# A change to a kernel

A Trainium2 kernel in raw Bass. Each change is traced through the code before it is run; then its result is given, and at the end why.

## The inputs

From the reference program:

~~~python
D_MODEL = 1024
BATCH = 1
SEQ = 256
DEPTH = 1
CHUNK = 64
PLE_DIM = 256
RMS_EPS = 1e-6
LN_EPS = 1e-5
SGU_HEADS = 8
SGU_HEAD_DIM = 128
SGU_WIDTH = SGU_HEADS * SGU_HEAD_DIM
SGU_LEN = 128
SSM_HEADS = 16
SSM_HEAD_DIM = 64
SSM_INNER = SSM_HEADS * SSM_HEAD_DIM
SSM_GROUPS = 4
SSM_STATE = 128
SSM_CONV = 4
SSD_CHUNK = 128
SSM_CONV_DIM = SSM_INNER + 2 * SSM_GROUPS * SSM_STATE
N_EXPERTS = 32
TOP_K = 4
D_FF_EXPERT = 1024
SWIGLU_LIMIT = 7.0
SWIGLU_ALPHA = 1.702
MOE_BLOCK = 256
OFF_U = 0
OFF_V = OFF_U + SGU_WIDTH
OFF_Z = OFF_V + SGU_WIDTH
OFF_XBC = OFF_Z + SSM_INNER
OFF_DT = OFF_XBC + SSM_CONV_DIM
OFF_GA = OFF_DT + SSM_HEADS
OFF_GB = OFF_GA + D_MODEL
IN_PROJ_DIM = OFF_GB + D_MODEL
kernel_name = "hybrid_sgu_ssd_moe_streaming_block"
_drawn_inputs = setup_inputs
def setup_inputs(seed: int = 0) -> dict:
    key = jax.random.key(seed)
    ks = iter(jax.random.split(key, 40))
    def nrm(shape, scale):
        return jax.random.normal(next(ks), shape, jnp.float32) * scale
    def gain(shape):
        return 1.0 + nrm(shape, 0.05)
    L = DEPTH
    dt0 = jnp.exp(jax.random.uniform(next(ks), (L, SSM_HEADS), jnp.float32)
                  * (math.log(0.1) - math.log(0.001)) + math.log(0.001))
    dt_bias = dt0 + jnp.log(-jnp.expm1(-dt0))
    a_log = jnp.log(jax.random.uniform(next(ks), (L, SSM_HEADS), jnp.float32, 1.0, 16.0))
    return {
        "x": nrm((BATCH, SEQ, D_MODEL), 1.0),
        "p": nrm((L, BATCH, SEQ, PLE_DIM), 1.0),
        "mix_norm": gain((L, D_MODEL)),
        "w_in": nrm((L, D_MODEL, IN_PROJ_DIM), D_MODEL ** -0.5),
        "sgu_ln_g": gain((L, SGU_WIDTH)),
        "sgu_ln_b": nrm((L, SGU_WIDTH), 0.02),
        "sgu_w": nrm((L, SGU_HEADS, SGU_LEN, SGU_LEN), SGU_LEN ** -0.5),
        "sgu_b": 1.0 + nrm((L, SGU_HEADS, SGU_LEN), 0.1),
        "conv_w": nrm((L, SSM_CONV, SSM_CONV_DIM), SSM_CONV ** -0.5),
        "conv_b": nrm((L, SSM_CONV_DIM), 0.02),
        "dt_bias": dt_bias,
        "a_log": a_log,
        "d_skip": 1.0 + nrm((L, SSM_HEADS), 0.1),
        "ssm_norm": gain((L, SSM_INNER)),
        "w_branch_a": nrm((L, SGU_WIDTH, D_MODEL), SGU_WIDTH ** -0.5),
        "w_branch_b": nrm((L, SSM_INNER, D_MODEL), SSM_INNER ** -0.5),
        "w_out": nrm((L, D_MODEL, D_MODEL), D_MODEL ** -0.5),
        "ffn_norm": gain((L, D_MODEL)),
        "w_router": nrm((L, D_MODEL, N_EXPERTS), D_MODEL ** -0.5),
        "b_router": nrm((L, N_EXPERTS), 0.01),
        "w1": nrm((L, N_EXPERTS, D_MODEL, 2 * D_FF_EXPERT), D_MODEL ** -0.5),
        "b1": nrm((L, N_EXPERTS, 2 * D_FF_EXPERT), 0.01),
        "w2": nrm((L, N_EXPERTS, D_FF_EXPERT, D_MODEL), D_FF_EXPERT ** -0.5),
        "b2": nrm((L, N_EXPERTS, D_MODEL), 0.01),
        "ple_norm": gain((L, D_MODEL)),
        "w_ple_gate": nrm((L, D_MODEL, D_MODEL), D_MODEL ** -0.5),
        "w_ple_proj": nrm((L, PLE_DIM, D_MODEL), PLE_DIM ** -0.5),
        "final_norm": gain((D_MODEL,)),
    }
def setup_inputs(seed=0):
    import zlib
    import numpy as np
    out = dict(_drawn_inputs(seed))
    spreads = {}
    factors = {'sgu_ln_b': 3.396, 'b1': 8.0, 'b2': 8.0, 'ple_norm': 7.762}
    for name, (base, spread) in spreads.items():
        noise = np.random.default_rng([zlib.crc32(name.encode()), seed]).standard_normal(out[name].shape)
        drawn = base * np.exp(spread * noise) if base else spread * noise
        out[name] = __import__('jax').numpy.asarray(drawn.astype(out[name].dtype))
    for name, factor in factors.items():
        out[name] = (out[name] * factor).astype(out[name].dtype)
    return out
~~~

## The kernel

This version passes the check below. Parts that the changes do not touch are left out, as marked.

~~~python
from contextlib import ExitStack
import concourse.bass as bass
from concourse import mybir
FP32 = mybir.dt.float32
FP32R = mybir.dt.float32r
I32 = mybir.dt.int32
ALU = mybir.AluOpType
ACT = mybir.ActivationFunctionType
AX = mybir.AxisListType
P = 128
D = 1024
TOKENS = 256
TT = TOKENS // P
KT = D // P
W = 512
HALVES = D // W
CHUNK = 64
SGU_HEADS = 8
HEADS = 16
HEAD_DIM = 64
GROUPS = 4
HPG = HEADS // GROUPS
# ... lines 23 to 29 left out
F = 1024
# ... lines 31 to 48 left out
HALF = KT * TOKENS
NATURAL = ("v", "u", "z", "ga", "gb", "wa", "wb", "wo", "pg")
WEIGHTS = [("xbc", b, j) for b in range(4) for j in range(2)]
WEIGHTS += [(n, b, kh) for n in NATURAL for b in range(2) for kh in range(2)]
HALF_OF = {name: i for i, name in enumerate(WEIGHTS)}
NB = 4
FIRST_WA = HALF_OF["wa", 0, 0]
SPLIT = HALF_OF["pg", 0, 0]
def unit_order():
    two = [(a, b) for a in range(TT) for b in range(2)]
    nat = lambda n: [(n, b, t) for b in range(HALVES) for t in range(TT)]
# ... lines 60 to 73 stand in the diff
    u += nat("ga") + [("yaT", t, h) for t, h in two] + nat("gb")
    u += [("wa", 0, t) for t in range(TT)] + [("ybT", t, h) for t, h in two] + [("wa", 1, t) for t in range(TT)]
    u += nat("wb")
    u += [("pT",)] + [("pp", 0, t) for t in range(TT)]
    u += [("mT", t, h) for t, h in two] + [("pp", 1, 0)] + nat("wo")
# ... lines 79 to 82 left out
UNIT = {name: i for i, name in enumerate(UNITS)}
BANKS = 8
ROWS = {"ple": 0, "sgu_b": 8, "conv_b": 16, "conv_w": 32, "ffn": 32 + TAPS * CONV_TILES}
NROWS = ROWS["ffn"] + KT
XBC_HALVES = 8
def build(nc, x_in, p_in, mix_norm, w_in, sgu_ln_g, sgu_ln_b, sgu_w, sgu_b, conv_w, conv_b, dt_bias,
# ... lines 89 to 91 left out
    with ctx:
        def sb(name, shape, dt=FP32):
            return ctx.enter_context(nc.sbuf_tensor(name, shape, dt))
        def sem(name):
            return ctx.enter_context(nc.semaphore(name))
        def alias(name, at, shape, dt=FP32R):
            with ExitStack() as inner:
                if at:
                    inner.enter_context(nc.sbuf_tensor(f"below_{name}", [P, at // 4], FP32))
                return inner.enter_context(nc.sbuf_tensor(name, shape, dt))
        X_AT, HT_AT = 0, TT * D * 4
        BLK_AT = HT_AT + KT * TOKENS * 4
        RING_AT = BLK_AT + NB * HALF * 4
        CHUNK_BYTES = 2 * F * 4
        XBC_AT = RING_AT + RING * CHUNK_BYTES
        GB_AT = XBC_AT + CONV_TILES * TOKENS * 4 + 4 * TT * D * 4
        esel = alias("esel", XBC_AT + 3712 * 4, [P, P])
        b1_pair = alias("b1_pair", GB_AT + D * 4, [P, D])
        a_hi = alias("a_hi", X_AT, [P, KT, TOKENS])
        a_lo = alias("a_lo", HT_AT, [P, KT, TOKENS])
        b_hi = alias("b_hi", RING_AT + 6 * CHUNK_BYTES, [P, KT, TOKENS])
        b_lo = alias("b_lo", RING_AT + 7 * CHUNK_BYTES, [P, KT, TOKENS])
        blk_hi1 = alias("blk_hi1", RING_AT, [P, NB, HALF])
        blk_hi2 = alias("blk_hi2", RING_AT + 8 * CHUNK_BYTES, [P, NB, HALF])
        blk_lo = alias("blk_lo", BLK_AT, [P, NB, HALF])
# ... lines 117 to 124 stand in the diff
        wring = sb("wring", [P, RING, 2 * F])
        xbcT = sb("xbcT", [P, CONV_TILES, TOKENS])
        vz = sb("vz", [P, 2, TT * D])
        u = sb("u", [P, TT, D])
        ga = sb("ga", [P, TT, D])
        gb = sb("gb", [P, TT, D])
        ident = sb("ident", [P, P])
        upper = sb("upper", [P, P])
# ... lines 133 to 142 left out
        alog = sb("alog", [P, HEADS])
        dskip = sb("dskip", [P, HEADS])
        ssq = sb("ssq", [P, TT])
        rstd = sb("rstd", [P, TT])
        rstd1 = sb("rstd1", [P, TT])
        table_out = sb("table_out", [P, 8])
        ssq1 = sb("ssq1", [P, TT, HALVES])
        part1 = sb("part1", [P, TT])
        ssq2 = sb("ssq2", [P, TT, HALVES])
        rstd2 = sb("rstd2", [P, TT])
        ssq3 = sb("ssq3", [P, TT, 3])
# ... lines 154 to 159 stand in the diff
        dtx = sb("dtx", [P, 6, TT, HEADS])
        dt = sb("dt", [P, TT, HEADS])
        adt = sb("adt", [P, TT, HEADS])
        acs = sb("acs", [P, TT, 2, HEADS])
        edec = sb("edec", [P, TT, 2, HEADS])
        n_extra = sb("n_extra", [1, 1], I32)
        ids = sb("ids", [1, OVF], I32)
        def chunk(i, a=0, n=2 * F):
            return wring[:, i, a:a + n]
        v, z = (vz[:, i, :].rearrange("p (t n) -> p t n", t=TT) for i in range(2))
        def pair(ap):
            return ap.rearrange("p a n -> p (a n)")
        slots = [pair(wring[:, 0:2, :]), pair(wring[:, 2:4, :]), pair(wring[:, 4:6, :]), pair(vz[:, :, :]),
                 pair(wring[:, 8:10, :]), pair(blk[:, 0:2, :]), pair(wring[:, 10:12, :]), pair(blk[:, 2:4, :]),
                 pair(wring[:, 6:8, :])]
        bnat = chunk(4, 0, 512).rearrange("p (g n) -> p g n", g=GROUPS)
# ... lines 176 to 181 stand in the diff
        xdt = chunk(8).rearrange("p (c n) -> p c n", c=TT)
        xs = chunk(9).rearrange("p (c n) -> p c n", c=TT)
        ln_g, ln_b = chunk(10, 0, D), chunk(10, D, D)
        sgu_nat = chunk(11, 0, D).rearrange("p (g s) -> p g s", g=SGU_HEADS)
        sgu_wT = chunk(11, D, D).rearrange("p (g s) -> p g s", g=SGU_HEADS)
# ... lines 187 to 248 left out
        wdt_high = sem("wdt_high")
        wdt_low = sem("wdt_low")
# ... lines 251 to 266 left out
        consts = sem("consts")
# ... lines 268 to 278 left out
        sig_done = sem("sig_done")
        dt_neg = sem("dt_neg")
        dt_exp = sem("dt_exp")
        dt_one = sem("dt_one")
# ... lines 283 to 288 stand in the diff
        decay_done = sem("decay_done")
        v_var = sem("v_var")
        v_rstd = sem("v_rstd")
        v_done = sem("v_done")
# ... lines 293 to 349 left out
        def bank_of(name):
            return banks[UNIT[name] % BANKS]
        def wait_filled(eng, name):
            i = UNIT[name]
            eng.wait_ge(filled[i % BANKS], i // BANKS + 1)
        def wait_empty(eng, name):
            i = UNIT[name]
            if i >= BANKS:
                eng.wait_ge(drained[i % BANKS], i // BANKS)
        def wait_taken(eng, *names):
            for name in names:
                i = UNIT[name]
                eng.wait_ge(drained[i % BANKS], i // BANKS + 1)
        def all_of(kind):
            return [n for n in UNITS if n[0] == kind]
        def full(name):
            return filled[UNIT[name] % BANKS]
        def empty(name):
            return drained[UNIT[name] % BANKS]
        def weights_used(eng, i):
            kind, b, part = WEIGHTS[i]
            if kind == "xbc":
                wait_filled(eng, (kind, b, part))
# ... lines 373 to 386 left out
        def bcast(ap, shape):
            return ap.to_broadcast(shape)
        block = ctx.enter_context(nc.Block())
        @block.sync
        def _(sp):
            def load_half(i):
                kind, b, part = WEIGHTS[i]
# ... lines 394 to 403 left out
                sp.dma_start(dst, src).then_inc(blk_loaded[i % NB], 16)
            def load(dst, src, done):
                sp.dma_start(dst, src).then_inc(done, 16)
# ... lines 407 to 427 left out
            load(sgu_nat, sgu_w[0].rearrange("g t s -> t g s"), sguw_loaded)
            load(ln_g, vec(sgu_ln_g), ln_loaded)
            load(ln_b, vec(sgu_ln_b), ln_loaded)
# ... lines 431 to 434 left out
                r = (c - W1C) * RW2 * P
                return w2[0, e, r:r + RW2 * P, :].rearrange("(p k) n -> p (k n)", k=RW2)
            def load_chunk(g):
                sp.dma_start(slots[g % NSLOT], chunk_src(g // NCH, g % NCH)).then_inc(loaded[g % NSLOT], 16)
# ... lines 439 to 444 stand in the diff
                    load(p_nat, p_in[0, 0].rearrange("(t p) n -> p t n", p=P), p_loaded)
                if i in (FIRST_WA + 1, FIRST_WA + 3):
                    load_chunk((i - FIRST_WA) // 2)
                if i == FIRST_WA + NB + 1:
                    sp.wait_ge(y_done, TT)
                    load_chunk(2)
                if i == HALF_OF["wb", 0, 0]:
                    sp.wait_ge(yssq_done, TT)
                    load(wpp, w_ple_proj[0].rearrange("(k p) n -> p k n", p=P), wpp_loaded)
                if i == HALF_OF["wb", 1, 0]:
                    wait_filled(sp, ("ybT", 1, 1))
# ... lines 456 to 458 left out
            sp.wait_ge(merged, 4)
# ... lines 460 to 462 left out
            wait_filled(sp, ("wo", 0, 1))
            load_chunk(4)
            load_chunk(5)
            sp.wait_ge(b1_low, 2)
            load(b2_all, b2[0], b2_loaded)
            wait_filled(sp, ("wo", 1, 1))
            for g in range(6, NSLOT):
                load_chunk(g)
            for g in range(NSLOT, 2 * NCH):
                sp.wait_ge(chunk_used, g - NSLOT + 1)
                load_chunk(g)
            with sp.Fori(0, (E - 2) // GROUP) as i:
                for r in range(GROUP):
                    for c in range(NCH):
                        g = NCH * (2 + r) + c
                        slot = g % NSLOT
                        sp.wait_ge(chunk_used, NCH * GROUP * i + (g - NSLOT + 1))
                        sp.dma_start(slots[slot], chunk_src(GROUP * i + (2 + r), c)).then_inc(loaded[slot], 16)
            for b in range(HALVES):
                sp.wait_ge(chunk_used, NCH * E - NSLOT + b + 1)
# ... lines 483 to 485 left out
            sp.wait_ge(chunk_used, NCH * E - NSLOT + 5)
            load(fnorm, final_norm.partition_broadcast(P), fnorm_loaded)
            sp.wait_ge(extra_done, 1)
            n = sp.value_load(n_extra[0:1, 0:1], min_val=0, max_val=OVF - 1)
            with sp.If(n > 0):
                sp.wait_ge(ovf_dve, 5)
                with sp.Fori(0, n) as q:
                    e = sp.value_load(ids[0:1, bass.ds(q, 1)], min_val=0, max_val=E - 1)
                    for c in range(NCH):
                        sp.wait_ge(chunk_used, NCH * q + (NCH * E + max(0, c - 3)))
                        sp.dma_start(slots[OVF_SLOTS[c]], chunk_src(e, c)).then_inc(ovf_loaded[c], 16)
            for t in range(TT):
                sp.wait_ge(out_ready, t + 1)
                if t:
                    sp.wait_ge(half_ready, 1)
                sp.dma_start(out[0, t * P:(t + 1) * P, :], xn[:, t, :]).then_inc(stored, 16)
            sp.wait_ge(stored, 16 * TT)
        @block.gpsimd
        def _(pool):
# ... lines 505 to 515 left out
            nc.gpsimd.affine_select(out=upper[:], in_=upper[:], compare_op=ALU.is_ge, fill=0.0, base=0,
                                    pattern=[[1, P]], channel_multiplier=-1)
            nc.gpsimd.affine_select(out=strict[:], in_=strict[:], compare_op=ALU.is_ge, fill=0.0, base=-1,
                                    pattern=[[1, P]], channel_multiplier=-1).then_inc(consts, 1)
            def subtract(dst, raw, hi, done):
                nc.gpsimd.tensor_tensor(dst, raw, hi.bitcast(FP32), ALU.subtract).then_inc(done, 1)
            for i in range(XBC_HALVES):
                for c in range(2):
                    pool.wait_ge(blk_high, rounded(i, c))
                    subtract(column_half(blk_lo[:, i % NB, :], c), column_half(blk[:, i % NB, :], c),
# ... lines 526 to 532 stand in the diff
                if i:
                    pool.wait_ge(b1_low, i)
                part = slice(r * E, (r + 1) * E)
                subtract(b1_pair[part, :], b1_raw[part, :], b1_pair[part, :], b1_low)
        @block.tensor
        def _(pe):
            mm = nc.tensor.matmul
            def transposes(name, parts):
                wait_empty(pe, name)
                bank = bank_of(name)
                for i, part in enumerate(parts):
                    k, m = part.shape
                    last = nc.tensor.transpose(bank[0:m, i * P:i * P + k], part, ident[0:k, 0:k])
                last.then_inc(full(name), 1)
            def dense(name, lhsT, rhs):
# ... lines 548 to 551 left out
                last.then_inc(full(name), 1)
            def three(out, lhs, rhs, start, stop):
                mm(out, lhs[1], rhs[0], start=start, stop=False)
                mm(out, lhs[0], rhs[0], start=False, stop=False)
                return mm(out, lhs[0], rhs[1], start=False, stop=stop)
            def natural(kind, hi, lo, blocks=range(HALVES), between=None):
                for b in blocks:
                    for t in range(TT):
                        wait_empty(pe, (kind, b, t))
                    for kh in range(2):
                        i = HALF_OF[kind, b, kh]
                        pe.wait_ge(nat_low, i - XBC_HALVES + 1)
                        for t in range(TT):
                            for kk in range(4):
                                k = 4 * kh + kk
                                cols = slice(t * P, (t + 1) * P)
                                last = three(bank_of((kind, b, t))[:, :], (hi[:, k, cols], lo[:, k, cols]),
                                             (high(i)[:, kk * W:(kk + 1) * W], blk_lo[:, i % NB, kk * W:(kk + 1) * W]),
                                             k == 0, k == KT - 1)
                            if kh == 1:
                                last.then_inc(full((kind, b, t)), 1)
                        if kh == 0:
                            last.then_inc(row_half_used, 1)
                            if between is not None:
                                between()
            pe.wait_ge(consts, 1)
# ... lines 578 to 586 left out
            for b in range(4):
                for j in range(2):
# ... lines 589 to 591 left out
                    for c in range(2):
# ... lines 593 to 596 left out
                        for k in range(KT):
                            mm(to, col(high(i), k), a_hi[:, k, :], start=(k == 0), stop=False)
                        pe.wait_ge(xbc_low, 2 * i + c + 1)
                        for k in range(KT):
                            mm(to, col(raw_lo, k), a_hi[:, k, :], start=False, stop=False)
                        if i == 0 and c == 0:
                            wait_taken(pe, *all_of("xT"))
                        for k in range(KT):
                            last = mm(to, col(high(i), k), a_lo[:, k, :], start=False, stop=(k == KT - 1))
                    last.then_inc(full(name), 1)
                    if i == 0:
# ... lines 608 to 621 stand in the diff
            pe.wait_ge(adt_done, 1)
            wait_empty(pe, ("acs",))
            for c in range(TT):
                mm(bank_of(("acs",))[:, c * 2 * HEADS:c * 2 * HEADS + HEADS], upper[:], adt[:, c, :], start=True, stop=True)
# ... lines 626 to 631 stand in the diff
                    transposes(("xs", c, h), [xbcT[:, 4 * h + i, c * P:(c + 1) * P] for i in range(4)])
            transposes(("bn",), [xbcT[:, B0 + g, 0:P] for g in range(GROUPS)])
            natural("u", a_hi, a_lo)
            for c in range(TT):
                name = ("cb", c)
                wait_empty(pe, name)
                for g in range(GROUPS):
                    last = mm(bank_of(name)[:, g * P:(g + 1) * P], xbcT[:, B0 + g, c * P:(c + 1) * P],
                              xbcT[:, C0 + g, c * P:(c + 1) * P], start=True, stop=True)
                last.then_inc(full(name), 1)
            pe.wait_ge(v_done, TT)
            wait_taken(pe, *all_of("sguw"))
            for c in range(TT):
                for h in range(2):
                    name = ("mix", c, h)
                    wait_empty(pe, name)
# ... lines 648 to 662 stand in the diff
            pe.wait_ge(xdt_done, 3)
            wait_taken(pe, ("bn",))
            for hf in range(2):
                name = ("state", hf)
                wait_empty(pe, name)
                for i in range(2):
                    g = 2 * hf + i
                    last = mm(bank_of(name)[:, i * GDIM:(i + 1) * GDIM], bnat[:, g, :], xdte[:, g * GDIM:(g + 1) * GDIM],
                              start=True, stop=True)
                last.then_inc(full(name), 1)
            def y_diag(c, hf):
                name = ("yd", c, hf)
                pe.wait_ge(decay_done, c * GROUPS + 2 * hf + 2)
# ... lines 676 to 680 left out
                last.then_inc(full(name), 1)
            def y_off(hf):
                name = ("yo", hf)
                wait_taken(pe, ("state", hf))
# ... lines 685 to 689 left out
                last.then_inc(full(name), 1)
# ... lines 691 to 747 left out
            logits(1, 1).then_inc(full(("logit",)), 1)
# ... lines 749 to 756 left out
            mm(rank[:, 2 * E:3 * E], ones[:], mask[:, 1, :], start=False, stop=True,
               skip_group_check=True).then_inc(full(name), 1)
# ... lines 759 to 859 left out
            with pe.If(n > 0):
# ... lines 861 to 865 left out
                mm(TB[0:E, 1:2], upper[0:E, 0:E], ecnt[:, 1:2], start=True, stop=True).then_inc(ovf_mm, 1)
# ... lines 867 to 877 left out
                mm(TB[0:1, 448:448 + OVF], row_id[:], onehot[0:E, E:E + OVF], start=True, stop=True).then_inc(ovf_mm, 1)
# ... lines 879 to 897 left out
            def gate(b, t, kh, to, at=0, n=W):
                pe.wait_ge(pg_low, 2 * b + kh + 1)
                pe.wait_ge(tail_low, TT * kh + t + 1)
                for k in range(4 * kh, 4 * kh + 4):
                    cols, tokens = slice(k * W + at, k * W + at + n), slice(t * P, (t + 1) * P)
# ... lines 903 to 918 left out
        def _(act):
            fn = nc.scalar.activation
            def split(i, parts=range(2)):
                act.wait_ge(blk_loaded[i % NB], 16 * (i // NB + 1))
                if i < XBC_HALVES:
                    for c in parts:
                        fn(column_half(high(i), c), column_half(blk[:, i % NB, :], c), ACT.Copy).then_inc(blk_high, 1)
                else:
                    fn(high(i), blk[:, i % NB, :], ACT.Copy).then_inc(blk_high, 1)
            act.wait_ge(consts, 1)
# ... lines 929 to 934 left out
            fn(rstd[:], ssq[:], ACT.Sqrt, bias=eps[:], scale=1.0 / D).then_inc(root_done, 1)
            def taps(b, j):
                name = ("xbc", b, j)
                wait_filled(act, name)
                for c in range(2):
                    ct = 4 * b + 2 * j + c
                    wcol = ROWS["conv_w"] + (TAPS - 1) * CONV_TILES + ct
                    last = fn(xbcT[:, ct, :], bank_of(name)[:, c * TOKENS:(c + 1) * TOKENS], ACT.Identity,
                              bias=paramT[:, ROWS["conv_b"] + ct:ROWS["conv_b"] + ct + 1], scale=paramT[:, wcol:wcol + 1])
# ... lines 944 to 949 left out
            def high_parts(kind, dst):
                for t in range(TT):
                    for h in range(2):
                        name = (kind, t, h)
                        wait_filled(act, name)
                        fn(dst[:, 4 * h:4 * h + 4, t * P:(t + 1) * P], seg4(bank_of(name)[:, :]),
                           ACT.Copy).then_inc(act_high, 1)
            split(0, [0])
            act.wait_ge(xn_done, 2 * TT)
            high_parts("xT", a_hi)
            split(0, [1])
            split(1)
# ... lines 962 to 968 stand in the diff
                if i:
                    split(i + 3)
# ... lines 971 to 976 stand in the diff
            fn(alog[:], alog[:], ACT.Exp)
            act.wait_ge(dt_one, 1)
            fn(dtx[:, 4], dtx[:, 3], ACT.Ln).then_inc(dt_ln, 1)
            def split_ahead(kind, b):
                for kh in range(2):
                    i = HALF_OF[kind, b, kh] + NB - 1
                    if i < SPLIT:
                        split(i)
            def natural(kind, func, dst):
                for b in range(HALVES):
                    if kind in NATURAL:
                        split_ahead(kind, b)
                    for t in range(TT):
                        wait_filled(act, (kind, b, t))
                        fn(dst[:, t, b * W:(b + 1) * W], bank_of((kind, b, t))[:, :], func).then_inc(empty((kind, b, t)), 1)
            def copy(name, dst, src=None):
# ... lines 993 to 998 stand in the diff
            copy(("bn",), bnat.rearrange("p g n -> p (g n)"))
            act.wait_ge(acs_done, 1)
            fn(edec[:], acs[:], ACT.Exp).then_inc(edec_done, 1)
            act.wait_ge(v_var, 1)
            fn(rstd[:], ssq[:], ACT.Sqrt).then_inc(v_rstd, 1)
# ... lines 1004 to 1013 stand in the diff
                else:
                    split_ahead("z", b)
                for t in range(TT):
                    wait_filled(act, ("z", b, t))
# ... lines 1018 to 1021 left out
            for t in range(TT):
                act.wait_ge(y_done, t + 1)
                for g in range(GROUPS):
# ... lines 1025 to 1029 left out
            for b in range(HALVES):
                if b:
                    split_ahead("ga", b)
                for t in range(TT):
                    name = ("ga", b, t)
                    wait_filled(act, name)
                    fn(ga[:, t, b * W:(b + 1) * W], bank_of(name)[:, :], ACT.Sigmoid).then_inc(empty(name), 1)
# ... lines 1037 to 1052 left out
            fn(b1_pair[:, :], b1_raw, ACT.Copy).then_inc(b1_high, 1)
            fn(table_out[:, 0:1], ones[:, 0:1], ACT.Sqrt)
            wait_taken(act, *all_of("mT"))
            for b in range(HALVES):
                for t in range(TT):
# ... lines 1058 to 1068 left out
                    fn(xp[:, t, b * W:(b + 1) * W].rearrange("p (c k q) -> p c q k", k=RW1, q=P),
                       half.rearrange("p (c q k) -> p c q k", k=RW1, q=P), ACT.Copy).then_inc(xp_done, 1)
# ... lines 1071 to 1080 left out
            def take_y(j):
                act.wait_ge(chunk_used, NCH * j + NCH)
                fn(y_sb, YB[:, :], ACT.Copy).then_inc(y_copied, 1)
            def gate_high(b, kh):
                act.wait_ge(pg_loaded[2 * b + kh], 16)
                act.wait_ge(chunk_used, NCH * E - NSLOT + 3 + b)
                for k in range(4 * kh, 4 * kh + 4):
                    gain = paramT[:, ROWS["ple"] + k:ROWS["ple"] + k + 1]
                    fn(pg_hi[b][:, k * W:(k + 1) * W], pg[b][:, k * W:(k + 1) * W], ACT.Copy, scale=gain).then_inc(pg_high, 1)
# ... lines 1090 to 1102 left out
            for h in range(2):
                for t in range(TT):
                    act.wait_ge(tail_filled, TT * h + t + 1)
                    fn(b_hi[:, 4 * h:4 * h + 4, t * P:(t + 1) * P], seg4(banks[4 + TT * h + t][:, :]),
                       ACT.Copy).then_inc(tail_high, 1)
# ... lines 1108 to 1117 left out
            fn(rstd2[:], ssq[:], ACT.Sqrt, bias=eps[:], scale=1.0 / D).then_inc(x2_root, 1)
# ... lines 1119 to 1124 left out
            def square(t, at, n, part, i):
                act.wait_ge(x3_done, i)
                act.wait_ge(x3_sq, i - 1) if i > 1 else act.wait_ge(x2_sq, 4)
                fn(sq_junk[:, 0:n], x[:, t, at:at + n], ACT.Square, accum_out=ssq3[:, t, part:part + 1]).then_inc(x3_sq, 1)
# ... lines 1129 to 1150 left out
            fn(xn[:, 1, 0:W], sg[:, 1, 0:W], ACT.Copy, scale=rstd3[:, 1:2]).then_inc(half_ready, 1)
        @block.vector
        def _(dve):
            ts, tt, stt = nc.vector.tensor_scalar, nc.vector.tensor_tensor, nc.vector.scalar_tensor_tensor
            cp = nc.vector.tensor_copy
            steps = [0]
            def link(ins):
                steps[0] += 1
                ins.then_inc(dve_step, 1)
                dve.wait_ge(dve_step, steps[0])
# ... lines 1161 to 1169 left out
            def low_parts(kind, hi, lo, n):
                for t in range(TT):
                    for h in range(2):
                        n += 1
                        dve.wait_ge(act_high, n)
                        cols = (slice(None), slice(4 * h, 4 * h + 4), slice(t * P, (t + 1) * P))
                        name = (kind, t, h)
                        tt(lo[cols], seg4(bank_of(name)[:, :]), hi[cols].bitcast(FP32),
                           ALU.subtract).then_inc(empty(name), 1)
            def weight_low(*halves):
# ... lines 1180 to 1185 stand in the diff
            for t in range(TT):
                for h in range(HALVES):
                    cols = slice(h * W, (h + 1) * W)
                    stt(v[:, t, cols], x[:, t, cols], rstd[:, t:t + 1], banks[6 + h][:, :], ALU.mult,
                        ALU.mult).then_inc(xn_done, 1)
            low_parts("xT", a_hi, a_lo, 0)
            wait_filled(dve, ("param",))
            cp(paramT[:], bank_of(("param",))[:, 0:NROWS]).then_inc(empty(("param",)), 1)
# ... lines 1194 to 1206 left out
            def conv_silu(b, j, n):
# ... lines 1208 to 1210 left out
                both = xbcT[:, ct:ct + 2, :].rearrange("p c t -> p (c t)")
                tt(both, both, bank_of(name)[:, :], ALU.mult).then_inc(empty(name), 1)
            order = [(b, j) for b in range(4) for j in range(2)]
# ... lines 1214 to 1228 left out
            stt(neg, raw, -1.0, raw, ALU.mult, ALU.min).then_inc(dt_neg, 1)
            dve.wait_ge(dt_exp, 1)
            ts(one, e_, 1.0, None, ALU.add).then_inc(dt_one, 1)
# ... lines 1232 to 1237 left out
            link(stt(dt[:], raw, 0.0, log_, ALU.max, ALU.add))
            stt(adt[:], dt[:], -1.0, alog[:].unsqueeze(1).to_broadcast([P, TT, HEADS]), ALU.mult, ALU.mult).then_inc(adt_done, 1)
            dve.wait_ge(adt_done, 1)
            cp(dtx[:, 5], dtx[:, 0]).then_inc(empty(("dt",)), 1)
            def take_small():
                link(nc.vector.memset(sgu_wT[CHUNK:P, :, 0:CHUNK], 0.0))
                for h in range(2):
                    name = ("sguw", h)
                    wait_filled(dve, name)
                    cp(sgu_wT[0:CHUNK, 4 * h:4 * h + 4, :], seg4(bank_of(name)[0:CHUNK, :]))
                    cp(sgu_wT[CHUNK:P, 4 * h:4 * h + 4, CHUNK:P], seg4(bank_of(name)[CHUNK:P, :])[:, :, CHUNK:P]).then_inc(empty(name), 1)
# ... lines 1249 to 1254 stand in the diff
                cp(dtx[:, 5], dtx[:, 0]).then_inc(empty(name), 1)
            for b in range(HALVES):
                if b:
                    take_small()
                weight_low(*([11, 12] if b == 0 else [13]))
# ... lines 1260 to 1262 left out
            link(last)
            for t in range(TT):
                last = nc.vector.bn_aggr(vmean[:, t, :], vstat[:, t].rearrange("p a b -> p (a b)"))
            link(last)
            link(ts(ssq[:], vmean[:, :, 1], LN_EPS, None, ALU.add))
            nc.vector.reciprocal(ssq[:], ssq[:]).then_inc(v_var, 1)
            weight_low(14)
            def heads(ap):
                return ap.rearrange("p (h n) -> p h n", n=HEAD_DIM)
            def per_head(ap):
                return ap.unsqueeze(2).to_broadcast([P, ap.shape[1], HEAD_DIM])
            for c in range(TT):
                wait_taken(dve, ("xs", c, 0), ("xs", c, 1))
                tt(heads(xdt[:, c, :]), heads(xs[:, c, :]), per_head(dt[:, c, :]), ALU.mult).then_inc(xdt_done, 1)
# ... lines 1277 to 1296 stand in the diff
                tt(cbm[:, c], seg4(bank_of(name)[:, :]), upper[:].unsqueeze(1).to_broadcast([P, GROUPS, P]),
                   ALU.mult).then_inc(empty(name), 1)
            weight_low(18)
            wait_taken(dve, *all_of("u"))
            for c in range(TT):
                for h in range(2):
                    name = ("mix", c, h)
                    wait_filled(dve, name)
                    for i in range(4):
                        g = 4 * h + i
                        r = ROWS["sgu_b"] + g
# ... lines 1308 to 1334 stand in the diff
                    weight_low(*([20] if b == 0 else [21, 22]))
                dve.wait_ge(zsig_done, i + 1)
                cols = z[:, t, b * W:(b + 1) * W]
                tt(cols, cols, bank_of(name)[:, :], ALU.mult).then_inc(empty(name), 1)
            wait_taken(dve, *all_of("z"))
            def y_take(c, hf):
                name = ("yd", c, hf)
                cols = xs[:, c, hf * W:(hf + 1) * W]
                wait_filled(dve, name)
                tt(cols, cols, bank_of(name)[:, :], ALU.add).then_inc(empty(name), 1)
                wait_taken(dve, name)
                if c:
# ... lines 1347 to 1349 left out
                    tt(heads(tmp), heads(bank_of(off)[:, :]), per_head(edec[:, 1, 0, 8 * hf:8 * hf + 8]), ALU.mult).then_inc(empty(off), 1)
                    wait_taken(dve, off)
                    link(tt(cols, cols, tmp, ALU.add))
            for c in range(TT):
                for hf in range(2):
                    y_take(c, hf)
                tt(z[:, c, :], z[:, c, :], xs[:, c, :], ALU.mult).then_inc(y_done, 1)
# ... lines 1357 to 1371 left out
            def gate_a(b):
                for t in range(TT):
                    name = ("wa", b, t)
                    cols = ga[:, t, b * W:(b + 1) * W]
                    wait_filled(dve, name)
                    tt(cols, cols, bank_of(name)[:, :], ALU.mult).then_inc(empty(name), 1)
# ... lines 1378 to 1383 left out
            for name in all_of("wb"):
# ... lines 1385 to 1387 left out
                cols = slice(b * W, (b + 1) * W)
                wait_filled(dve, name)
                tt(gb[:, t, cols], gb[:, t, cols], bank_of(name)[:, :], ALU.mult).then_inc(empty(name), 1)
                wait_taken(dve, name)
                tt(ga[:, t, cols], ga[:, t, cols], gb[:, t, cols], ALU.add).then_inc(merged, 1)
# ... lines 1393 to 1395 left out
            def residual(b, t):
                name = ("wo", b, t)
                cols = x[:, t, b * W:(b + 1) * W]
                wait_filled(dve, name)
                tt(cols, cols, bank_of(name)[:, :], ALU.add).then_inc(empty(name), 1)
            def residual_T(t, h):
                name = ("fT", t, h)
                wait_filled(dve, name)
                cp(hT[:, 4 * h:4 * h + 4, t * P:(t + 1) * P], seg4(bank_of(name)[:, :])).then_inc(empty(name), 1)
            for h in range(2):
# ... lines 1406 to 1409 left out
                if h == 0:
                    dve.wait_ge(x1_sq, TT)
                    ts(part1[:], ssq1[:, :, 0], 1.0 / D, RMS_EPS, ALU.mult, ALU.add).then_inc(x1_part, 1)
# ... lines 1413 to 1418 left out
            last.then_inc(empty(name), 1)
# ... lines 1420 to 1425 left out
            ts(ngm, top[:, :, 0], -1.0, None, ALU.mult).then_inc(neg_max, 1)
# ... lines 1427 to 1430 left out
            tt(mask, lg2[:, :, 0:E], lg[:, :, 0:E], ALU.not_equal).then_inc(mask_done, 1)
# ... lines 1432 to 1436 left out
            tt(gj[:, :, 0:E], ex, gsum.unsqueeze(2).to_broadcast([P, TT, E]), ALU.mult).then_inc(gate_done, 1)
# ... lines 1438 to 1448 left out
            def take_gathered():
                tt(xgT, YB[:, :].rearrange("p (k s) -> p k s", k=KT),
                   fgain[:, :].unsqueeze(2).to_broadcast([P, KT, SLOTS]), ALU.mult).then_inc(xg_done, 1)
            select(0)
            dve.wait_ge(gateT_filled, 1)
            cp(gateT, TB[0:E, 0:TOKENS]).then_inc(gateT_done, 1)
            cp(cnt, rank[0:1, 2 * E:3 * E]).then_inc(empty(("rank",)), 1)
# ... lines 1456 to 1466 left out
            def expert(j, last_one=False):
# ... lines 1468 to 1475 left out
                ts(g_sb, GLU[:, :], LIMIT, None, ALU.min).then_inc(g_done, 1)
                ts(lin_sb, LIN[:, :], LIMIT, -LIMIT, ALU.min, ALU.max).then_inc(loop_step, 1)
                dve.wait_ge(loop_step, 2 * j + 1)
                stt(act_sb, lin_sb, 1.0, g_sb, ALU.add, ALU.mult).then_inc(loop_step, 1)
# ... lines 1480 to 1493 left out
            def gate_low(b, kh):
                for k in range(4 * kh, 4 * kh + 4):
                    gain = paramT[:, ROWS["ple"] + k:ROWS["ple"] + k + 1]
                    dve.wait_ge(pg_high, KT * b + k + 1)
# ... lines 1498 to 1502 left out
            with dve.If(n > 0):
# ... lines 1504 to 1507 left out
                stt(ecnt[:, 1:2], ecnt[:, 0:1], 3.0 * SLOTS, ecnt[:, 1:2], ALU.is_gt, ALU.add).then_inc(ovf_dve, 1)
# ... lines 1509 to 1514 left out
                stt(onehot[0:E, E:E + OVF], slot_id[0:E, 0:OVF], ecnt[:, 2:3], ohtmp, ALU.is_lt, ALU.mult).then_inc(ovf_dve, 1)
                ts(rankT, TB[0:E, P:P + TOKENS], ecnt[:, 3:4], None, ALU.add).then_inc(ovf_dve, 1)
# ... lines 1517 to 1530 left out
            for h in range(2):
                for t in range(TT):
                    cols = x[:, t, h * W:(h + 1) * W]
                    dve.wait_ge(acc_done, TT if h else t + 1)
                    tt(cols, cols, ACC[t][h][:, :], ALU.add).then_inc(x2_done, 1)
            for h in range(2):
                for t in range(TT):
                    cols = (slice(None), slice(4 * h, 4 * h + 4), slice(t * P, (t + 1) * P))
                    dve.wait_ge(tail_high, TT * h + t + 1)
                    tt(b_lo[cols], seg4(banks[4 + TT * h + t][:, :]), b_hi[cols].bitcast(FP32),
                       ALU.subtract).then_inc(tail_low, 1)
# ... lines 1542 to 1545 left out
            tt(ssq[:], ssq2[:, :, 0], ssq2[:, :, 1], ALU.add).then_inc(x2_sum, 1)
            dve.wait_ge(x2_root, 1)
            nc.vector.reciprocal(rstd2[:], rstd2[:]).then_inc(x2_rstd, 1)
            def embedded(t, at, n, i):
                cols = (slice(None), t, slice(at, at + n))
                dve.wait_ge(tail_sig, i)
                link(tt(sg[cols], sg[cols], yproj[cols], ALU.mult))
                tt(x[cols], x[cols], sg[cols], ALU.add).then_inc(x3_done, 1)
            def finish(t, cols):
                stt(xn[:, t, cols], x[:, t, cols], rstd3[:, t:t + 1], fnorm[:, cols], ALU.mult, ALU.mult).then_inc(out_ready, 1)
# ... lines 1556 to 1559 left out
            tt(sg[:, 1, 0:W], x[:, 1, 0:W], fnorm[:, 0:W], ALU.mult).then_inc(spread_done, 1)
            dve.wait_ge(x3_sq, 2)
            ts(part3[:, 0:1], ssq3[:, 0, 0:1], 1.0 / D, RMS_EPS, ALU.mult, ALU.add).then_inc(x3_part, 1)
# ... lines 1563 to 1572 left out
            ts(part3[:, 1:2], part3[:, 1:2], 1.0 / D, RMS_EPS, ALU.mult, ALU.add).then_inc(x3_part, 1)
# ... lines 1574 to 1599 left out
~~~

## The check

Each version is built for the chip and then run in the instruction-level simulator with its race detector on. The run must end, and the outputs must be finite and agree with the reference within bounds. A version can fail by a data race, a semaphore race, a deadlock, NaN or inf, wrong values, a read of memory that it has not written, or a refusal by the build. The simulator fills memory that was never written with NaN and refuses most reads of bytes that still belong to an earlier tile.

## Change 1, to the kernel above

~~~diff
--- before.py
+++ after.py
@@ -60,14 +60,13 @@
     u = [("xT", t, h) for t, h in two]
     u += [("xbc", 0, 0), ("param",)]
     u += [("xbc", b, j) for b in range(4) for j in range(2)][1:]
-    u += [("dt",)]
+    u += [("dtT",), ("dt",)]
     u += nat("v")
     u += [("sguw", h) for h in range(2)]
-    u += [("acs",)] + [("xs", c, h) for c, h in two] + [("bn",)]
+    u += [("acs",), ("acsT",)] + [("xs", c, h) for c, h in two] + [("bn",)]
     u += nat("u")
     u += [("cb", c) for c in range(TT)]
     u += [("mix", c, h) for c, h in two]
-    u += [("seg", c, g) for c in range(TT) for g in range(GROUPS)]
     u += nat("z")
     u += [("state", h) for h in range(2)]
     u += [("yd", 0, 0), ("yd", 0, 1), ("yd", 1, 0), ("yo", 0), ("yd", 1, 1), ("yo", 1)]
@@ -117,8 +116,7 @@
         pg_hi = [alias("pg_hi0", BLK_AT, [P, KT * W]), alias("pg_hi1", RING_AT + 10 * CHUNK_BYTES, [P, KT * W])]
         pg_lo = [alias("pg_lo0", XBC_AT + CONV_TILES * TOKENS * 4, [P, KT * W]),
                  alias("pg_lo1", RING_AT + 8 * CHUNK_BYTES, [P, KT * W])]
-        wdt_hi = alias("wdt_hi", RING_AT + 4 * CHUNK_BYTES + 1792 * 4, [P, KT * HEADS])
-        wdt_lo = alias("wdt_lo", RING_AT + 4 * CHUNK_BYTES + 1920 * 4, [P, KT * HEADS])
+        wdt2 = alias("wdt2", RING_AT + 4 * CHUNK_BYTES + 1792 * 4, [P, KT, 2, HEADS])
         x = sb("x", [P, TT, D])
         hT = sb("hT", [P, KT, TOKENS])
         blk = sb("blk", [P, NB, HALF])
@@ -154,6 +152,9 @@
         part3 = sb("part3", [P, TT])
         rstd3 = sb("rstd3", [P, TT])
         eps = sb("eps", [P, 1])
+        dsel = sb("dsel", [2 * HEADS, HEADS])
+        nacs = sb("nacs", [P, TT, HEADS])
+        acs_rows = nc.dram_tensor("acs_rows", [TT, HEADS * P], FP32).ap()
         vstat = sb("vstat", [P, TT, 2, 6])
         vmean = sb("vmean", [P, TT, 2])
         yssq = sb("yssq", [P, TT, GROUPS])
@@ -176,6 +177,8 @@
         cbm = chunk(4, 512, 1024).rearrange("p (c g q) -> p c g q", c=TT, g=GROUPS)
         prow = chunk(4, 1536, P)
         wdt = chunk(4, 1664, KT * HEADS).rearrange("p (k h) -> p k h", k=KT)
+        acsT = chunk(4, 1536, TT * P)[0:HEADS, :]
+        dtT = chunk(5, 0, TOKENS)[0:2 * HEADS, :]
         state = chunk(5, 0, D)
         xdte = chunk(5, D, D)
         decay = [chunk(6 + c).rearrange("p (h q) -> p h q", h=HEADS) for c in range(TT)]
@@ -283,6 +286,11 @@
         dt_ln = sem("dt_ln")
         adt_done = sem("adt_done")
         acs_done = sem("acs_done")
+        nacs_done = sem("nacs_done")
+        bounded = sem("bounded")
+        dsel_set = sem("dsel_set")
+        acs_stored = sem("acs_stored")
+        acs_spread = [sem(f"acs_spread{c}") for c in range(TT)]
         edec_done = sem("edec_done")
         xdt_done = sem("xdt_done")
         dexp_done = sem("dexp_done")
@@ -439,6 +447,13 @@
             for i in range(NB, SPLIT):
                 weights_used(sp, i - NB)
                 load_half(i)
+                if i == HALF_OF["z", 0, 0]:
+                    wait_taken(sp, ("acsT",))
+                    load(acs_rows.rearrange("c (h q) -> h c q", h=HEADS), acsT.rearrange("h (c q) -> h c q", c=TT), acs_stored)
+                if i == HALF_OF["z", 0, 1]:
+                    sp.wait_ge(acs_stored, 16)
+                    for c in range(TT):
+                        load(decay[c].rearrange("p h q -> p (h q)"), acs_rows[c, :].partition_broadcast(P), acs_spread[c])
                 if i == HALF_OF["gb", 0, 0]:
                     wait_filled(sp, ("yo", 1))
                     load(ssm_gain.rearrange("p g n -> p (g n)"), vec(ssm_norm), ssm_loaded)
@@ -526,7 +541,7 @@
                              column_half(high(i), c), xbc_low)
                 if i == XBC_HALVES - 3:
                     pool.wait_ge(wdt_high, 1)
-                    subtract(wdt_lo[:], wdt.rearrange("p k h -> p (k h)"), wdt_hi[:], wdt_low)
+                    subtract(wdt2[:, :, 1, :], wdt, wdt2[:, :, 0, :], wdt_low)
             pool.wait_ge(xbc_low, 2 * XBC_HALVES)
             pool.wait_ge(b1_high, 1)
             for i, r in enumerate((1, 3)):
@@ -608,14 +623,22 @@
                         pe.wait_ge(rows_loaded, 16 * 5)
                         transposes(("param",), [prow[0:NROWS, :]])
             pe.wait_ge(wdt_low, 1)
-            wait_empty(pe, ("dt",))
-            for t in range(TT):
+            wait_empty(pe, ("dtT",))
+            for part in (a_hi, a_lo):
                 for k in range(KT):
-                    cols, heads = slice(t * P, (t + 1) * P), slice(k * HEADS, (k + 1) * HEADS)
-                    last = three(bank_of(("dt",))[:, t * HEADS:(t + 1) * HEADS], (a_hi[:, k, cols], a_lo[:, k, cols]),
-                                 (wdt_hi[:, heads], wdt_lo[:, heads]), k == 0, k == KT - 1)
-            last.then_inc(full(("dt",)), 1)
-            natural("v", a_hi, a_lo)
+                    last = mm(bank_of(("dtT",))[0:2 * HEADS, 0:TOKENS], wdt2[:, k].rearrange("p a h -> p (a h)"), part[:, k, :],
+                              start=(part is a_hi and k == 0), stop=(part is a_lo and k == KT - 1))
+            last.then_inc(full(("dtT",)), 1)
+            def time_steps():
+                pe.wait_ge(dsel_set, 1)
+                wait_taken(pe, ("dtT",))
+                wait_empty(pe, ("dt",))
+                for t in range(TT):
+                    last = mm(bank_of(("dt",))[:, t * HEADS:(t + 1) * HEADS], dtT[:, t * P:(t + 1) * P], dsel[:, :],
+                              start=True, stop=True)
+                last.then_inc(full(("dt",)), 1)
+            natural("v", a_hi, a_lo, [0], time_steps)
+            natural("v", a_hi, a_lo, [1])
             pe.wait_ge(sguw_loaded, 16)
             for h in range(2):
                 transposes(("sguw", h), [sgu_nat[:, 4 * h + i, :] for i in range(4)])
@@ -626,6 +649,10 @@
                 last = mm(bank_of(("acs",))[:, c * 2 * HEADS + HEADS:(c + 1) * 2 * HEADS], ones[:], adt[:, c, :],
                           start=True, stop=True)
             last.then_inc(full(("acs",)), 1)
+            wait_empty(pe, ("acsT",))
+            for c in range(TT):
+                last = mm(bank_of(("acsT",))[0:HEADS, c * P:(c + 1) * P], adt[:, c, :], upper[:], start=True, stop=True)
+            last.then_inc(full(("acsT",)), 1)
             wait_taken(pe, *all_of("xbc"))
             for c in range(TT):
                 for h in range(2):
@@ -648,15 +675,6 @@
                     for i in range(4):
                         g = 4 * h + i
                         last = mm(bank_of(name)[:, i * P:(i + 1) * P], sgu_wT[:, g, :], v[:, c, g * P:(g + 1) * P],
-                                  start=True, stop=True)
-                    last.then_inc(full(name), 1)
-            for c in range(TT):
-                for g in range(GROUPS):
-                    name = ("seg", c, g)
-                    wait_empty(pe, name)
-                    for r in range(HPG):
-                        h = g * HPG + r
-                        last = mm(bank_of(name)[:, r * P:(r + 1) * P], bcast(adt[:, c, h:h + 1], [P, P]), upper[:],
                                   start=True, stop=True)
                     last.then_inc(full(name), 1)
             natural("z", a_hi, a_lo)
@@ -962,7 +980,7 @@
             split(2)
             split(3)
             act.wait_ge(small_loaded, 16 * 7)
-            fn(wdt_hi[:], wdt.rearrange("p k h -> p (k h)"), ACT.Copy).then_inc(wdt_high, 1)
+            fn(wdt2[:, :, 0, :], wdt, ACT.Copy).then_inc(wdt_high, 1)
             wait_taken(act, ("param",))
             order = [(b, j) for b in range(4) for j in range(2)]
             for i, bj in enumerate(order):
@@ -971,6 +989,8 @@
                 taps(*bj)
                 if i:
                     conv_sigmoid(*order[i - 1])
+            wait_filled(act, ("dtT",))
+            fn(dtT, bank_of(("dtT",))[0:2 * HEADS, 0:TOKENS], ACT.Copy).then_inc(empty(("dtT",)), 1)
             conv_sigmoid(*order[-1])
             act.wait_ge(dt_neg, 1)
             fn(dtx[:, 2], dtx[:, 1], ACT.Exp).then_inc(dt_exp, 1)
@@ -993,6 +1013,8 @@
                 wait_filled(act, name)
                 fn(dst, bank_of(name)[:, :] if src is None else src, ACT.Copy).then_inc(empty(name), 1)
             natural("v", ACT.Gelu, v)
+            wait_filled(act, ("acsT",))
+            fn(acsT, bank_of(("acsT",))[0:HEADS, 0:TT * P], ACT.Copy).then_inc(empty(("acsT",)), 1)
             for c in range(TT):
                 for h in range(2):
                     copy(("xs", c, h), xs[:, c, h * W:(h + 1) * W])
@@ -1004,10 +1026,13 @@
             natural("u", ACT.Gelu, u)
             split(HALF_OF["z", 1, 1])
             for c in range(TT):
-                for g in range(GROUPS):
-                    wait_taken(act, ("seg", c, g))
-                    d = decay[c][:, g * HPG:(g + 1) * HPG, :]
-                    fn(d, d, ACT.Exp).then_inc(dexp_done, 1)
+                act.wait_ge(nacs_done, 1)
+                for h in range(HEADS):
+                    if h % 8 == 0:
+                        act.wait_ge(bounded, 2 * c + h // 8 + 1)
+                    last = fn(decay[c][:, h, :], decay[c][:, h, :], ACT.Exp, bias=nacs[:, c, h:h + 1])
+                    if h % HPG == HPG - 1:
+                        last.then_inc(dexp_done, 1)
             for b in range(HALVES):
                 if b == 0:
                     split(HALF_OF["ga", 0, 0])
@@ -1180,6 +1205,8 @@
                 for i in halves:
                     dve.wait_ge(blk_high, rounded(i))
                     tt(blk_lo[:, i % NB, :], blk[:, i % NB, :], high(i).bitcast(FP32), ALU.subtract).then_inc(nat_low, 1)
+            dve.wait_ge(consts, 1)
+            tt(dsel[:, :], ident[0:2 * HEADS, 0:HEADS], ident[0:2 * HEADS, HEADS:2 * HEADS], ALU.add).then_inc(dsel_set, 1)
             dve.wait_ge(root_done, 1)
             link(nc.vector.reciprocal(rstd[:], rstd[:]))
             dve.wait_ge(gain_spread, 1)
@@ -1249,6 +1276,7 @@
                 name = ("acs",)
                 wait_filled(dve, name)
                 both = bank_of(name)[:, 0:TT * 2 * HEADS].rearrange("p (c a h) -> p c a h", c=TT, a=2)
+                ts(nacs[:], both[:, :, 0, :], -1.0, None, ALU.mult).then_inc(nacs_done, 1)
                 link(cp(acs[:, :, 0, :], both[:, :, 0, :]))
                 tt(acs[:, :, 1, :], both[:, :, 1, :], acs[:, :, 0, :], ALU.subtract).then_inc(acs_done, 1)
                 dve.wait_ge(acs_done, 1)
@@ -1277,20 +1305,20 @@
             dve.wait_ge(edec_done, 1)
             dve.wait_ge(xdt_done, TT)
             tt(heads(xdte), heads(xdt[:, 0, :]), per_head(edec[:, 0, 1, :]), ALU.mult).then_inc(xdt_done, 1)
-            for c in range(TT):
-                tt(heads(xs[:, c, :]), heads(xs[:, c, :]), per_head(dskip[:]), ALU.mult)
             weight_low(15)
             dve.wait_ge(v_rstd, 1)
             dve.wait_ge(ln_loaded, 32)
             for t in range(TT):
-                last = ts(v[:, t, :], v[:, t, :], vmean[:, t, 0:1], rstd[:, t:t + 1], ALU.subtract, ALU.mult)
+                last = stt(v[:, t, :], v[:, t, :], vmean[:, t, 0:1], ln_g, ALU.subtract, ALU.mult)
             link(last)
             for t in range(TT):
-                last = tt(v[:, t, :], v[:, t, :], ln_g, ALU.mult)
-            link(last)
-            for t in range(TT):
-                tt(v[:, t, :], v[:, t, :], ln_b, ALU.add).then_inc(v_done, 1)
-            weight_low(16, 17)
+                stt(v[:, t, :], v[:, t, :], rstd[:, t:t + 1], ln_b, ALU.mult, ALU.add).then_inc(v_done, 1)
+            for c in range(TT):
+                dve.wait_ge(acs_spread[c], 16)
+                for hf in range(2):
+                    d, hs = decay[c][:, 8 * hf:8 * hf + 8, :], slice(8 * hf, 8 * hf + 8)
+                    tt(d, d, acs[:, c, 0, hs].unsqueeze(2).to_broadcast([P, 8, P]), ALU.min).then_inc(bounded, 1)
+                weight_low(16 + c)
             for c in range(TT):
                 name = ("cb", c)
                 wait_filled(dve, name)
@@ -1308,27 +1336,15 @@
                         cols = u[:, c, g * P:(g + 1) * P]
                         last = stt(cols, bank_of(name)[:, i * P:(i + 1) * P], paramT[:, r:r + 1], cols, ALU.add, ALU.mult)
                     last.then_inc(empty(name), 1)
-            def segments(c, g):
-                name = ("seg", c, g)
-                wait_filled(dve, name)
-                for r in range(HPG):
-                    h = g * HPG + r
-                    last = ts(decay[c][:, h, :], bank_of(name)[:, r * P:(r + 1) * P], acs[:, c, 0, h:h + 1], 0.0,
-                              ALU.subtract, ALU.min)
-                last.then_inc(empty(name), 1)
-            def decays(c, g, n):
-                dve.wait_ge(dexp_done, n + 1)
-                d = decay[c][:, g * HPG:(g + 1) * HPG, :]
-                tt(d, d, cbm[:, c, g, :].unsqueeze(1).to_broadcast([P, HPG, P]), ALU.mult).then_inc(decay_done, 1)
             weight_low(19)
             wait_taken(dve, ("cb", 0), ("cb", 1))
-            order = [(c, g) for c in range(TT) for g in range(GROUPS)]
-            for i, cg in enumerate(order):
-                segments(*cg)
-                if i >= 2:
-                    decays(*order[i - 2], i - 2)
-            for i in (-2, -1):
-                decays(*order[i], len(order) + i)
+            for c in range(TT):
+                for g in range(GROUPS):
+                    dve.wait_ge(dexp_done, c * GROUPS + g + 1)
+                    d = decay[c][:, g * HPG:(g + 1) * HPG, :]
+                    tt(d, d, cbm[:, c, g, :].unsqueeze(1).to_broadcast([P, HPG, P]), ALU.mult).then_inc(decay_done, 1)
+            for c in range(TT):
+                tt(heads(xs[:, c, :]), heads(xs[:, c, :]), per_head(dskip[:]), ALU.mult)
             for i, name in enumerate(all_of("z")):
                 _, b, t = name
                 if t == 0:
~~~

### Trace

1. Hunks in order.
- Units: `dtT` and `acsT` added, eight `seg` removed.
- `wdt_hi`/`wdt_lo` become `wdt2` [P,8,2,16].
- New SBUF `dsel` and `nacs`; new DRAM `acs_rows`.
- Views `acsT` (chunk 4, 1536..1791, 16 rows) and `dtT` (chunk 5, 0..255, 32 rows).
- Semaphores `nacs_done`, `bounded`, `dsel_set`, `acs_stored`, `acs_spread[2]`.
- SP: store at i=16, broadcasts at i=17.
- Pool: low part of `wdt2`.
- PE: `dtT` product, `time_steps` inside the v pass, `acsT` product, seg block gone.
- ACT: `wdt2` copy, `dtT` copy, `acsT` copy, sixteen Exps per chunk with bias.
- DVE: `dsel`, `nacs`, fused layer norm, `min` on decay, cb multiply without segments, `dskip` product moved late.

2. Bank numbering. xT 0-3, xbc00 4, param 5, other xbc 6-12, dtT 13, dt 14, v 15-18, sguw 19-20, acs 21, acsT 22, xs 23-26, bn 27, u 28-31, cb 32-33, mix 34-37, z 38-41, state 42-43, yd/yo 44-49. dtT (bank 5) needs param drained. dt (bank 6) needs xbc(0,1). acs (bank 5) needs dtT, drained by ACT to 2. acsT (bank 6) needs dt, drained by DVE to 2; ACT then makes 3. u(1,0)=30 needs that 3. Every new unit has one fill and one drain, so the per-bank counts stay exact. Later units shift by -6; pinned tail banks such as `banks[4 + TT * h + t]` are reached through left-out lines.

3. dtT arithmetic. lhsT `wdt2[:, k]` is [128,32], rhs [128,256], output 32x256 in one bank; sixteen matmuls, start only on a_hi k=0, stop only on a_lo k=7. Rows 0-15 hold high weights, 16-31 low. `dsel` = ident columns 0..15 plus 16..31 over 32 rows, so `dtT.T @ dsel` adds row h and row h+16. The result lands in the same dt columns as before, with lo·lo added. Two start=True groups in bank 6 run one after the other on disjoint columns; the second clears bits, not data.

4. `wdt2` bytes. Floats 1792..2047 of chunk 4: exactly 256. ACT writes part 0 from `wdt` [P,8,16], Pool waits `wdt_high` and writes part 1, PE waits `wdt_low`. Shapes agree, and no bytes are shared with `wdt` (1664..1791).

5. Does `acsT` overwrite live data? It covers `prow` and `wdt`. `prow` is read by a PE transpose before the acsT matmuls; `wdt` is last read by Pool, whose `wdt_low` PE awaited before dtT. ACT writes after `wait_filled(act, ("acsT",))`. The PE chain orders both. `dtT` shares bytes with `state`, written only after the state fill, later on PE than the `time_steps` read.

6. Can `time_steps` deadlock? PE enters it after v(0,0), which needs nat_low 1, the low part of weight 8. ACT splits 4..10 in the xbc loop, ahead of its dt work. DVE's `weight_low` for 8..10 falls in left-out lines 1194-1228, whose position relative to the dt wait is not printed. From the printed code: `dsel_set` comes from DVE at the start after `consts`; dtT is drained by ACT, which waits only on its fill; dt needs unit 6, drained by conv_silu. ACT's later `dt_neg` wait needs dt, which needs no further ACT split. No printed cycle.

7. acsT values: `adt[:, c, :]` as lhsT with `upper` gives out[h,q] = sum over s<=q, the same cumulative sum as acs, transposed. adt is complete by `adt_done`. ACT copies it after v and before xs. PE fills it before xs, so ACT does not stall on later PE work.

8. SP store. At i=16, weights_used(12) needs u(0,0) half consumed, then `wait_taken(sp, ("acsT",))` waits drained[6] >= 3. Store [16,2,128] to DRAM, full 16 awaited at i=17 before both broadcasts. The Trainium skill's DMA page says only a completion semaphore orders a dependent DMA; `sp.wait_ge(acs_stored, 16)` is that. Each broadcast has its own semaphore, so no partial-count mix arises. Destination chunks 6 and 7 have as printed other names b_hi/b_lo only, used later.

9. Cycle around u? Load 17 needs u(0,1) filled; load 18 follows the stored wait. ACT splits 15,16 at u b=0 and 17,18 at b=1. PE fills all u with nat_low 5..8, from DVE `weight_low` 12..15, all issued before the acs_spread wait. u banks 4..7 need sguw, acs, acsT, xs, all drained by then. DVE at acs_spread[0] waits only on SP. `weight_low(16)` needs split 16, done without DVE; 17 likewise. Closed.

10. DVE cb now comes after the bounded ops. PE cb needs xs drained, mix needs `v_done` (already given), z(1,0)=40 needs cb drained and nat_low 11. DVE supplies 18 and 19 after split 18 and 19, neither waiting on DVE. ACT reaches the Exps after split 19 and waits bounded 1,2,3,4; DVE gives all four before cb. No wait points backward.

11. Decay math. Row value acs[q], partition value acs[s]: min(acs q, acs s) - acs s = min(difference,0). Bias `nacs` is the exact negative; h=0 waits 2c+1, h=8 waits 2c+2. dexp_done reaches 4 after c=0 and 8 after c=1; DVE waits c*4+g+1. y_diag (1,1) waits decay_done 8, reached. Masked entries become exp(0)=1 times zero in cbm.

12. Removed waits. seg fills and drains ordered nothing else in print; `decays` keeps its dexp_done wait, and `cb` taken precedes it. Fused norm: (v-mean)*g, link, times rstd plus b: the same algebra, after `v_rstd` and `ln_loaded` 32. Operands are SBUF starting at partition 0.

13. Is the late `xs * dskip` read stale? The vector page warns that program order does not make a same-engine read safe. Between it and `y_take` stands `wait_taken(dve, *all_of("z"))`, on increments of later DVE instructions in a strict FIFO queue. That closes it. xdt reads of xs finished by `xdt_done >= TT`.

14. `nacs` and `acs` both read bank 5 before its drain. Growth is 192 bytes per partition; the total cannot be formed with declarations left out, nor the semaphore count.

15. Weighing: no printed line yields a fault. The riskiest new access is the DMA write and DVE read of decay through DRAM, closed by `acs_stored` 16 and `acs_spread[c]` 16. Residual risk lies in the unseen place of `weight_low(8)` and the tail bank shift. A pass is forecast.

Verdict before the run: it passes the check (chance of passing: 77 in 100).

### Result

The version passed the check. It also gave the right result on a Trainium2 chip.

## Why change 1 passed

A near version produced NaN or inf:

~~~text
NonfiniteError: dt.float32@wring_set+14080:[[24576, 128], [1, 128]]_acted has 216 nonfinite elements, 1.318359375%
~~~

From that version to this one:

~~~diff
--- before.py
+++ after.py
@@ -288,4 +288,5 @@
         acs_done = sem("acs_done")
         nacs_done = sem("nacs_done")
+        bounded = sem("bounded")
         dsel_set = sem("dsel_set")
         acs_stored = sem("acs_stored")
@@ -1026,7 +1027,8 @@
             split(HALF_OF["z", 1, 1])
             for c in range(TT):
-                act.wait_ge(acs_spread[c], 16)
                 act.wait_ge(nacs_done, 1)
                 for h in range(HEADS):
+                    if h % 8 == 0:
+                        act.wait_ge(bounded, 2 * c + h // 8 + 1)
                     last = fn(decay[c][:, h, :], decay[c][:, h, :], ACT.Exp, bias=nacs[:, c, h:h + 1])
                     if h % HPG == HPG - 1:
@@ -1312,5 +1314,10 @@
             for t in range(TT):
                 stt(v[:, t, :], v[:, t, :], rstd[:, t:t + 1], ln_b, ALU.mult, ALU.add).then_inc(v_done, 1)
-            weight_low(16, 17)
+            for c in range(TT):
+                dve.wait_ge(acs_spread[c], 16)
+                for hf in range(2):
+                    d, hs = decay[c][:, 8 * hf:8 * hf + 8, :], slice(8 * hf, 8 * hf + 8)
+                    tt(d, d, acs[:, c, 0, hs].unsqueeze(2).to_broadcast([P, 8, P]), ALU.min).then_inc(bounded, 1)
+                weight_low(16 + c)
             for c in range(TT):
                 name = ("cb", c)
@@ -1336,5 +1343,5 @@
                     dve.wait_ge(dexp_done, c * GROUPS + g + 1)
                     d = decay[c][:, g * HPG:(g + 1) * HPG, :]
-                    stt(d, d, 1.0, cbm[:, c, g, :].unsqueeze(1).to_broadcast([P, HPG, P]), ALU.min, ALU.mult).then_inc(decay_done, 1)
+                    tt(d, d, cbm[:, c, g, :].unsqueeze(1).to_broadcast([P, HPG, P]), ALU.mult).then_inc(decay_done, 1)
             for c in range(TT):
                 tt(heads(xs[:, c, :]), heads(xs[:, c, :]), per_head(dskip[:]), ALU.mult)
~~~

The easiest break is overflow in the Exp. `adt` is negative, so the running sum falls. In the entries that `upper` masks out, at q < s, acs[q] - acs[s] is positive and can grow large. `tt(d, d, acs[:, c, 0, hs].unsqueeze(2).to_broadcast([P, 8, P]), ALU.min)` lowers each row value that is above acs[s] to acs[s]. With `bias=nacs[:, c, h:h + 1]` the argument is then at most 0. ACT waits on `bounded` 2c+1 at h=0 and 2c+2 at h=8.

The near version ran Exp directly on the spread rows and applied `ALU.min` with 1.0 afterwards. Its message fits: `wring_set+14080` is 12288 (chunk 6) + 1792, which is 14*128, so c=0, h=14. The 216 nonfinite elements of 16384 are 1.318359375%. The name `_acted` points to the activation result. The later min would have turned +inf into 1 before `cbm`, but the simulator stops at the infinite intermediate. The deciding rule comes from the message together with the code's arithmetic; the ScalarE page gives `func(scale * in + bias)`. The old kernel was protected by `ALU.subtract, ALU.min` with 0.0 in `segments`. The near version on a chip: not run.

The trace in hindsight. The forecast was right. Step 11 decided it: min(acs q, acs s) - acs s is min(difference, 0), and the `bounded` waits match. It never says that an unbounded Exp overflows, and step 15 names the DMA path as the riskiest access instead.
Step 8 is false in "have as printed other names b_hi/b_lo only": chunks 6 and 7 are also `pair(wring[:, 6:8, :])` in `slots`, loaded by `for g in range(6, NSLOT)` after `wait_filled(sp, ("wo", 1, 1))`.
Step 6 rested on left-out lines for the place of weights 8 to 10, as did the tail banks in step 2 and the space total in step 14. The pass settles these for the simulator, and the chip gave the right result.

To carry over. When a masked exponential is computed from spread sums, check that its argument is bounded before the Exp: a min or mask afterwards leaves an infinite intermediate, which this checker reports.
